# A change to a kernel

A Trainium2 kernel in raw Bass. Each change is traced through the code before it is run; then its result is given, and at the end why.

## The inputs

From the reference program:

~~~python
D_MODEL = 2048
BATCH = 1
SEQ = 256
DEPTH = 1
D_FF = 5632
A_HEADS = 8
A_HEAD_DIM = 128
Q_LORA = 512
KV_LORA = 256
IDX_HEADS = 16
IDX_DIM = 128
TOPK_MAX = 256
Q_BLOCK = 128
B_HEADS = 8
B_HEAD_DIM = 128
CONV_WIDTH = 4
CHUNK = 64
B_WIDTH = B_HEADS * B_HEAD_DIM
D_MIX = A_HEADS * A_HEAD_DIM + B_WIDTH
IN_SPLITS = (Q_LORA, KV_LORA, IDX_DIM, IDX_HEADS, B_WIDTH, B_WIDTH, B_WIDTH, B_WIDTH, B_HEADS, B_HEADS)
D_IN = sum(IN_SPLITS)
DEEPNORM_ALPHA = (2.0 * DEPTH) ** 0.25
DEEPNORM_BETA = (8.0 * DEPTH) ** -0.25
EPS = 1e-6
kernel_name = 'hybrid_dsa_gdn_macaron_block'
~~~

The reference program's inputs, by name, type and shape:

~~~text
x: float32 [1, 256, 2048]
ffn1_w_gate: float32 [1, 2048, 5632]
ffn1_w_up: float32 [1, 2048, 5632]
ffn1_w_down: float32 [1, 5632, 2048]
ln1_g: float32 [1, 2048]
ln1_b: float32 [1, 2048]
w_in: float32 [1, 2048, 5024]
q_norm_g: float32 [1, 512]
kv_norm_g: float32 [1, 256]
w_uq: float32 [1, 512, 8, 128]
w_uk: float32 [1, 8, 128, 256]
w_uv: float32 [1, 8, 256, 128]
w_q_idx: float32 [1, 512, 2048]
k_idx_ln_g: float32 [1, 128]
k_idx_ln_b: float32 [1, 128]
conv_w: float32 [1, 4, 3072]
a_log: float32 [1, 8]
dt_bias: float32 [1, 8]
o_norm_g: float32 [1, 128]
w_out: float32 [1, 2048, 2048]
ln2_g: float32 [1, 2048]
ln2_b: float32 [1, 2048]
ffn2_w_gate: float32 [1, 2048, 5632]
ffn2_w_up: float32 [1, 2048, 5632]
ffn2_w_down: float32 [1, 5632, 2048]
ln3_g: float32 [1, 2048]
ln3_b: float32 [1, 2048]
~~~

## The kernel

This version passes the check below. Parts that the changes do not touch are left out, as marked.

~~~python
from contextlib import ExitStack
import concourse.bass as bass
from concourse import mybir
ALU = mybir.AluOpType
ACT = mybir.ActivationFunctionType
F32 = mybir.dt.float32
F32R = mybir.dt.float32r
I32 = mybir.dt.int32
AX_X = mybir.AxisListType.X
P = 128
BANK = 512
EPS = 1e-6
ALPHA = 2.0 ** 0.25
UNIT_KT = 2
RAW_SLOTS = 8
SPLIT_SLOTS = 3
# ... lines 17 to 21 left out
KB = 1024
# ... lines 23 to 26 left out
def ring_place(u, units, slots):
    if slots != SPLIT_SLOTS:
        return u % slots
    back = {0: 0, 1: 2, 2: 1}[units % slots]
    middle = max(1, units // 2)
    steps_back = min(max(u - middle, 0), back)
    return (u - 2 * steps_back) % slots
class Stream:
# ... lines 35 to 38 left out
        at, loads = 0, [0] * RAW_SLOTS
# ... lines 40 to 48 left out
    def index(self, p, it, u):
        return it * self.phases[p].units + (self.base[p] + u)
# ... lines 51 to 57 left out
    def freed(self, p, it, u, slots):
# ... lines 59 to 66 left out
        else:
            prev = [v for v in range(n) if ring_place(v, n, slots) == s]
            c = prev[-1] - n + 1 if prev else -n
            if not over:
                if p > 0:
                    m = self.phases[p - 1].units
                    prev = [v for v in range(m) if ring_place(v, m, slots) == s]
                    before = prev[-1] - m + 1 if prev else -m
                    c = max(c, before) if self.phases[p].iters > 1 else before
                elif isinstance(it, int) and it == 0:
                    return None
        return it * n + (self.base[p] + c)
def hybrid_block(nc, x, x_t, ffn1_w_gate, ffn1_w_up, ffn1_w_down, ln1_g, ln1_b, w_in, q_norm_g, kv_norm_g,
# ... lines 80 to 83 left out
    KT = D // P
# ... lines 85 to 94 left out
    TAPS = conv_w.shape[1]
    S = T * P
# ... lines 97 to 106 left out
    KU = KT // UNIT_KT
    DOWN_U = FT // UNIT_KT
# ... lines 109 to 111 left out
    F1GU, F1D, WA, WZ, WB, WC, WQI, WUQ, WO, F2GU, F2D = range(11)
    QI_CHUNKS, UQ_CHUNKS, QU = IH * ID // BANK, AH * AD // BANK, QT // UNIT_KT
    st = Stream([
        Phase("ffn1 gate and up", GATE_CHUNKS, 2 * KU, BANK),
        Phase("ffn1 down", OUT_CHUNKS, DOWN_U, BANK),
        Phase("w_in: latents and index key", 1, A_ITERS * KU, A_W),
# ... lines 118 to 120 left out
        Phase("w_q_idx", 1, QI_CHUNKS * QU, BANK),
        Phase("w_uq", 1, UQ_CHUNKS * QU, BANK),
        Phase("w_out", OUT_CHUNKS, KU, BANK),
        Phase("ffn2 gate and up", GATE_CHUNKS, 2 * KU, BANK),
# ... lines 125 to 131 stand in the diff
        def at(name, offset, shape, dt=F32):
            return nc.alloc_sbuf_tensor_at(name, shape, dt, offset=offset)
        def mz(name, kb, shape, dt=F32):
            return at(name, MZ + int(kb * KB), shape, dt)
        raw = at("raw", base, [P, RAW_SLOTS, UNIT_KT, BANK])
        whi = at("whi", base + 32 * KB, [P, SPLIT_SLOTS, UNIT_KT, BANK], F32R)
        wlo = at("wlo", base + 44 * KB, [P, SPLIT_SLOTS, UNIT_KT, BANK], F32R)
        xT = at("xT", base + 56 * KB, [P, KT, 2, S], F32R)
        resid = at("resid", base + 88 * KB, [P, T, D])
        hT = mz("hT", 0, [P, FT, 2, S], F32R)
        edge = mz("edge", 16, [P, EDGES, 2, UNIT_KT, BANK], F32R)
# ... lines 143 to 146 left out
        qkvT = mz("qkvT", 0, [P, CONV_TILES, S])
        zab = mz("zab", 24, [P, T, Z_COLS])
        lat = mz("lat", 90.5, [P, T, A_COLS])
        xs = mz("xs", 40, [P, 4, S + TAPS - 1])
# ... lines 151 to 157 left out
        th = mz("th", 66.5, [P, 4, S])
# ... lines 159 to 162 left out
        cqT = mz("cqT", 90.5, [P, QT, 2, S], F32R)
        ckv = mz("ckv", 58.5, [P, T, KR])
        ckvT = mz("ckvT", 60.5, [P, RT, S])
        kidxT = mz("kidxT", 62.5, [P, S])
# ... lines 167 to 181 left out
        qidxT = at("qidxT", base + 56 * KB, [P, IH, S])
        qT = at("qT", base + 72 * KB, [P, AH, S])
        wuk = at("wuk", base + 80 * KB, [P, RT, AH, AD])
        sel = mz("sel", 12, [P, T, S])
        ndist_i = mz("ndist_i", 12, [P, T, S], I32)
# ... lines 187 to 228 left out
        acc0 = psum("acc0", [P, 2, BANK])
        acc1 = psum("acc1", [P, 2, BANK])
# ... lines 231 to 238 left out
        sem = Sems()
        raw_loaded = [sem(f"raw_loaded{i}") for i in range(RAW_SLOTS)]
        hi_done, lo_done, unit_used = sem("hi_done"), sem("lo_done"), sem("unit_used")
        acc0a_done = sem("acc0a_done")
        acc0_free = [sem("acc0a_free"), sem("acc0b_free")]
        acc1_free = [sem("acc1a_free"), sem("acc1b_free")]
# ... lines 245 to 247 left out
        def load_unit(sp, p, it, u, src):
            s = ring_place(u, st.phases[p].units, RAW_SLOTS)
            free = st.freed(p, it, u, RAW_SLOTS)
            if free is not None:
                wait(sp, lo_done, free)
# ... lines 253 to 275 left out
        def split_hi(act, p, it, u):
# ... lines 277 to 279 left out
            act.wait_ge(raw_loaded[r], st.loaded(p, it, u))
            if free is not None:
                wait(act, unit_used, free)
            act.activation(hi[:, s, :, 0:w], raw[:, r, :, 0:w], ACT.Copy).then_inc(hi_done, 1)
        def split_lo(dve, p, it, u):
# ... lines 285 to 287 left out
            dve.wait_ge(hi_done, st.index(p, it, u + 1))
            dve.tensor_tensor(lo[:, s, :, 0:w], raw[:, r, :, 0:w], hi[:, s, :, 0:w].bitcast(F32),
                              ALU.subtract).then_inc(lo_done, 1)
        def token_mm(pe, p, it, u, acc, half, stat, kt0, first, last):
# ... lines 292 to 294 left out
            for k in range(UNIT_KT):
                kt = kt0 + k
# ... lines 297 to 302 left out
        def unit_mm(pe, p, it, u, acc, free, n_chunk, moving, stat, kt0, first, last, a_done=None):
            n = st.phases[p].units
            s = ring_place(u, n, SPLIT_SLOTS)
            pe.wait_ge(lo_done, st.index(p, it, u + 1))
            for half in range(2):
                if first and n_chunk is not None:
                    wait(pe, free[half], n_chunk)
                if moving == "w":
                    ins = token_mm(pe, p, it, u, acc, half, stat, kt0, first, last)
                else:
                    for c in range(2):
                        cols = slice((2 * half + c) * P, (2 * half + c) * P + P)
                        o = acc[:, half, c * S:c * S + S]
                        for k in range(UNIT_KT):
                            hi, lo = stat[:, kt0 + k, 0, :], stat[:, kt0 + k, 1, :]
                            end = last and k == UNIT_KT - 1
                            pe.matmul(o, whi[:, s, k, cols], hi, start=first and k == 0 and c == 0,
                                      stop=False, skip_group_check=True)
                            pe.matmul(o, whi[:, s, k, cols], lo, start=False, stop=False,
                                      skip_group_check=True)
                            ins = pe.matmul(o, wlo[:, s, k, cols], hi, start=False, stop=end,
                                            skip_group_check=True)
                if half == 0 and last and a_done is not None:
                    ins.then_inc(a_done, 1)
            ins.then_inc(unit_used, 1)
        def exit_units(pe, p, stat, by_tile, entry):
            n, it = st.phases[p].units, st.phases[p].iters - 1
            for half in range(2):
                for u in range(n - by_tile, n):
                    if half == 0:
                        pe.wait_ge(lo_done, st.index(p, it, u + 1))
# ... lines 334 to 336 left out
                    if half == 1:
                        ins.then_inc(unit_used, 1)
                if half == 0:
                    ins.then_inc(acc0a_done, 1)
        def halves(bank):
            return bank.rearrange("p (k s) -> p k s", k=2)
# ... lines 343 to 358 left out
        def tile_to_xT_pe(pe, e, q, t):
# ... lines 360 to 363 left out
            pe.wait_ge(sem("ln_out"), 2 * OUT_CHUNKS * (e - 1) + NORM_ORDER.index((q, t)) + 1)
# ... lines 365 to 368 left out
        def tile_to_xT_act(act, e, q, t):
            act.wait_ge(sem("xT_ps"), quarter_of(e, q, t))
            act.activation(xT[:, 4 * q:4 * q + 4, 0, t * P:t * P + P],
                           quarter_bank(q, t).rearrange("p (k s) -> p k s", k=4), ACT.Copy).then_inc(sem("xT_hi"), 1)
# ... lines 373 to 379 left out
        def entry_units(pe, e, p):
            def half_unit(v, half):
                c, k = ENTRY[v]
                pe.wait_ge(lo_done, st.index(p, 0, v + 1))
                pe.wait_ge(sem("xT_lo"), 4 + quarter_of(e, k // 2, half))
                if k == 0:
                    pe.wait_ge((acc0_free, acc1_free)[c][half], (n0, n1)[c][p])
                ins = token_mm(pe, p, 0, v, (acc0, acc1)[c], half, xT, 2 * k, k == 0, k == KU - 1)
                if half == 1:
                    ins.then_inc(unit_used, 1)
                elif c == 0 and k == KU - 1:
                    ins.then_inc(acc0a_done, 1)
# ... lines 392 to 455 left out
        def first_hi(act, kt, landed, done):
            act.wait_ge(landed, 16)
            act.activation(xT[:, kt, 0, :], x_raw[:, kt, :], ACT.Copy).then_inc(done, 1)
        def to_xT_act(act, q):
            if q == 0:
                first_hi(act, slice(0, UNIT_KT), sem("x_first"), sem("xT_hi_first"))
                split_first_hi(act)
                split_hi(act, F1GU, 0, 1)
                first_hi(act, slice(UNIT_KT, 4), sem("x_loaded0"), sem("xT_hi"))
                return
            first_hi(act, slice(4 * q, 4 * q + 4), sem(f"x_loaded{q}"), sem("xT_hi"))
# ... lines 467 to 474 left out
        def to_xT_dve(dve, q):
            if q == 0:
                first_lo(dve, slice(0, UNIT_KT), sem("xT_hi_first"), 1, sem("xT_lo_first"))
                split_first_lo(dve)
                split_lo(dve, F1GU, 0, 1)
                first_lo(dve, slice(UNIT_KT, 4), sem("xT_hi"), 1, sem("xT_lo"))
                return
            first_lo(dve, slice(4 * q, 4 * q + 4), sem("xT_hi"), q + 1, sem("xT_lo"))
# ... lines 483 to 494 left out
        def norm_columns(dve, e, t, cols, done):
            dve.wait_ge(sem("ln_rstd"), T * e + t + 1)
            dve.wait_ge(sem("ln_gains"), 32 * (e + 1))
            dve.scalar_tensor_tensor(out=resid[:, t, cols], in0=resid[:, t, cols], scalar=mv[:, t, 0:1],
                                     in1=ln_g[:, cols], op0=ALU.subtract, op1=ALU.mult).then_inc(sem("ln_mid"), 1)
            dve.wait_ge(sem("ln_mid"), done)
            dve.scalar_tensor_tensor(out=resid[:, t, cols], in0=resid[:, t, cols], scalar=rstd[:, t:t + 1],
                                     in1=ln_b[:, cols], op0=ALU.mult, op1=ALU.add).then_inc(sem("ln_out"), 1)
# ... lines 503 to 539 left out
        def split_first_hi(act):
            for k, (landed, done) in enumerate(((sem("raw_first"), sem("first_split")), (raw_loaded[0], hi_done))):
                act.wait_ge(landed, 16)
                act.activation(whi[:, 0, k, :], raw[:, 0, k, :], ACT.Copy).then_inc(done, 1)
# ... lines 544 to 548 left out
        def first_unit_mm(pe):
            for k in range(UNIT_KT):
                pe.wait_ge((sem("first_split"), lo_done)[k], 2 - k)
# ... lines 552 to 558 left out
            ins.then_inc(unit_used, 1)
# ... lines 560 to 582 left out
        def hT_pe(pe, f, c):
            for half in range(2):
                pe.wait_ge(acc1_free[half], c + n1[GU[f]])
# ... lines 586 to 590 left out
        def hT_act(act, f, c):
            act.wait_ge(sem("hT_ps"), c + f * GATE_CHUNKS)
            act.activation(hT[:, bass.ds(4 * (c - 1), 4), 0, :], tp_pair(0), ACT.Copy).then_inc(sem("hT_hi"), 1)
# ... lines 594 to 598 left out
        def gate_times_up(dve, f, c):
            dve.wait_ge(unit_used, st.index(GU[f], c, 0))
            for t in range(T):
                dve.wait_ge(acc0_free[t], c + n0[GU[f]])
                dve.tensor_tensor(gated[:, t], gated[:, t], acc1[:, t], ALU.mult).then_inc(acc1_free[t], 1)
# ... lines 604 to 638 left out
        def ffn_act(act, f, last):
            def gate_up(c, prev):
# ... lines 641 to 643 left out
                for u in range(LEAD if prev or f == 0 else ENTRY_SPLITS, 2 * KU + LEAD):
# ... lines 645 to 649 left out
                    if u == gate_read:
                        act.wait_ge(unit_used, st.index(GU[f], c, gate_read - 1))
                        if prev or f > 0:
                            act.wait_ge(sem("hT_ps"), c + f * GATE_CHUNKS)
                        act.activation(gated[:], acc0[:], ACT.Tanh, scale=0.5).then_inc(sem("tanh_gate"), 1)
# ... lines 655 to 666 left out
        def resid_add(dve, p, c, scale, in_phase, t):
            cols = bass.ds(c * BANK, BANK)
            if t == 0:
                dve.wait_ge(acc0a_done, c + (n0[p] + 1))
            else:
                dve.wait_ge(unit_used, st.index(p, c, in_phase))
            dve.scalar_tensor_tensor(out=resid[:, t, cols], in0=acc0[:, t], scalar=scale,
                                     in1=resid[:, t, cols], op0=ALU.mult, op1=ALU.add)\
               .then_inc(acc0_free[t], 1)
        def resid_stats(dve, p, c, t):
            dve.wait_ge(acc0_free[t], c + (n0[p] + 1))
# ... lines 678 to 692 left out
        def ffn_dve(dve, f, last):
            def gate_up(c, prev):
# ... lines 695 to 699 left out
                for u in range(LEAD if prev or f == 0 else ENTRY_SPLITS, 2 * KU + LEAD):
# ... lines 701 to 705 left out
                    if u == gate_read:
                        dve.wait_ge(sem("tanh_gate"), c + (f * GATE_CHUNKS + 1))
                        for t in range(T):
                            dve.scalar_tensor_tensor(out=gated[:, t], in0=gated[:, t], scalar=1.0, in1=acc0[:, t],
                                                     op0=ALU.add, op1=ALU.mult).then_inc(acc0_free[t], 1)
# ... lines 711 to 806 left out
        def mixer_pool(pool):
            pool.wait_ge(unit_used, st.index(WA, 0, 0))
# ... lines 809 to 813 left out
            pool.wait_ge(unit_used, st.index(WZ, 0, 0))
            pool.memset(xs[:, :, 0:TAPS - 1], 0.0).then_inc(sem("xs_th_free"), 1)
            pool.wait_ge(sem("lat_ss"), 2 * T)
            pool.wait_ge(sem("k_mv"), T)
            pool.tensor_scalar(rs[:, 0], ss[:, 0], 1.0 / QR, EPS, ALU.mult, ALU.add).then_inc(sem("lat_rs"), 1)
            pool.tensor_scalar(rs[:, 1], ss[:, 1], 1.0 / KR, EPS, ALU.mult, ALU.add).then_inc(sem("lat_rs"), 1)
            pool.tensor_scalar(rs[:, 2], kmv[:, :, 1], EPS, None, ALU.add).then_inc(sem("lat_rs"), 1)
# ... lines 821 to 872 left out
            for lvl in range(1, LEVELS + 1):
# ... lines 874 to 884 left out
                if lvl == 1:
                    pool.wait_ge(unit_used, st.index(WQI, 0, 0))
# ... lines 887 to 891 left out
            pool.iota(ndist_i[:], pattern=[[-P, T], [1, S]], base=0, channel_multiplier=-1).then_inc(sem("ndist"), 1)
# ... lines 893 to 908 left out
            for t in range(T):
                ro = sm("ro")[:, t]
                pool.wait_ge(sem("o_ms"), t + 1)
                pool.tensor_scalar(ro, sm("sso")[:, t], EPS, None, ALU.add).then_inc(sem("o_r"), 1)
# ... lines 913 to 915 left out
            pool.wait_ge(unit_used, st.index(WO, 2, 0))
# ... lines 917 to 920 left out
        def score_bank(i):
            return halves(tp[:, (i + 2) % 4])
        def kT_bank(pair):
            return halves((acc0, acc1)[pair // 2][:, pair % 2])
        def att_first(h):
            return acc0[:, h // 4, (h % 4) * P:(h % 4) * P + P]
        def att_second(h):
            return halves(tp[:, h // 2])[:, h % 2, :]
        def o_bank(h):
            return (acc0[:, 0], acc0[:, 1], tp[:, 2], tp[:, 3])[h % 4][:, 0:S]
        def all_heads(acc):
            return acc[:].rearrange("p b (h c) -> p (b h) c", h=4)
        def yT_banks(q):
            return (acc1[:], tp[:, 0:2])[q].rearrange("p b (k s) -> p (b k) s", k=2)
        def z_of(t):
            return zab[:, t, 0:BW].rearrange("p (h d) -> p h d", d=BD)
        def mixer_act(act):
            def read_tile(p, c, units, dst, t, col0=0):
                if t == 0:
                    act.wait_ge(acc0a_done, c + (n0[p] + 1))
                else:
                    act.wait_ge(unit_used, st.index(p, c, units))
                w = st.phases[p].width
                act.activation(dst[:, t, bass.ds(c * w + col0, w)], acc0[:, t, 0:w], ACT.Copy)\
                   .then_inc(acc0_free[t], 1)
            def read_latents(c, t):
                act.wait_ge(unit_used, st.index(WA, 0, (KU + 4, 2 * KU)[c]))
                act.activation(lat[:, t, c * A_W:c * A_W + A_W], (acc0, acc1)[c][:, t, 0:A_W], ACT.Copy)\
                   .then_inc((acc0_free, acc1_free)[c][t], 1)
# ... lines 950 to 953 left out
            entry_splits_act(act, 1, WA)
            for u in range(ENTRY_SPLITS, 2 * KU + LEAD):
                split_hi(act, WA, 0, u)
                if u in (13, 14):
                    read_latents(0, u - 13)
# ... lines 959 to 965 stand in the diff
                               accum_out=ss[:, 1, t:t + 1]).then_inc(sem("lat_ss"), 1)
            for u in range(LEAD, KU):
                split_hi(act, WZ, 0, u)
                if u in (2, 3):
                    read_latents(1, u - 2)
                if u in (4, 5):
                    latent_squares(u - 4)
# ... lines 973 to 998 stand in the diff
                qkv_chunk(c, True)
            act.wait_ge(sem("lat_norm"), 3 * T)
            def square_group(g):
# ... lines 1002 to 1004 left out
                if g < 4:
                    act.activation(group(ktok, *GROUPS[g]), heads4(token_bank(g)), ACT.Copy).then_inc(sem("ktok"), 1)
            for c in range(C_ITERS):
                for u in range(LEAD, KU + LEAD):
                    i = c * KU + u
                    split_hi(act, WC, c, u)
                    if i == 2:
                        act.wait_ge(sem("lat_ps"), 1)
                        act.activation(cqT[:, :, 0, :], tp_pair(0), ACT.Copy).then_inc(sem("cqT_hi"), 1)
                    if i == 3:
                        act.activation(ckvT[:], halves(tp[:, 2]), ACT.Copy).then_inc(sem("latT"), 1)
                        act.activation(kidxT[:], tp[:, 3, 0:S], ACT.Copy).then_inc(sem("latT"), 1)
# ... lines 1017 to 1032 left out
                    if 13 <= i < 17:
                        n = i - 13
                        act.wait_ge(sem("v_ps"), n + 1)
                        act.activation(group(vb, *GROUPS[n]), heads4(v_bank(n)), ACT.Copy).then_inc(sem("vtok"), 1)
# ... lines 1037 to 1040 left out
                    if 17 <= i < 21:
# ... lines 1042 to 1044 left out
                        act.activation(kbT[:, n % 2], heads4(kbT_bank(n)), ACT.Copy).then_inc(sem("kbT"), 1)
                    if u >= KU:
                        read_tile(WC, c, KU, zab, u - KU)
            def x_first(t):
                act.wait_ge(sem("x0_ps"), t + 1)
                act.activation(xinv[:, t], heads8(x_bank(t)), ACT.Copy).then_inc(sem("x0"), 1)
            x_first(0)
            for w in range(LATENT_UNITS):
# ... lines 1053 to 1055 left out
                if u % QU == QU - 1:
                    j, dst = u // QU, (qidxT if p == WQI else qT)
                    for half in range(2):
                        if half == 0:
                            act.wait_ge(acc0a_done, n0[p] + j + 1)
                        else:
                            act.wait_ge(unit_used, st.index(p, 0, u + 1))
                        act.activation(dst[:, 4 * j + 2 * half:4 * j + 2 * half + 2, :], halves(acc0[:, half]),
                                       ACT.Copy).then_inc(acc0_free[half], 1)
                if w == 0:
                    x_first(1)
                for m in items_behind(w):
                    lvl, kind, t = item(m)
                    if kind == 0:
                        act.wait_ge(sem("t1_ps"), T * (lvl - 1) + t + 1)
                        rows = slice(0, P) if lvl <= LEVELS else LOWER
                        act.activation(t1[rows, t], heads8(x_bank(t)[rows]), ACT.Copy).then_inc(sem("t1"), 1)
                    if kind == 2:
                        act.wait_ge(sem("x_ps"), T * (lvl - 1) + t + 1)
                        rows = slice(0, P) if lvl < LEVELS else UPPER
                        act.activation(xinv[rows, t], heads8(x_bank(t)[rows]), ACT.Copy).then_inc(sem("x_up"), 1)
                if w % 2:
                    split_hi(act, p, 0, u + LEAD)
                if 1 <= w < 5:
                    t, cols = (w - 1) // 2, slice(BANK * ((w - 1) % 2), BANK * ((w - 1) % 2) + BANK)
                    act.wait_ge(acc0_free[t], n0[WQI])
                    wait(act, sem("z"), w - 2)
                    act.activation(thz[:, w % 2], zab[:, t, cols], ACT.Tanh, scale=0.5).then_inc(sem("thz"), 1)
# ... lines 1084 to 1089 left out
            for pair in range(AH // 2):
                act.wait_ge(sem("kT_ps"), pair + 1)
                act.activation(kT[:, 2 * pair:2 * pair + 2, :], kT_bank(pair), ACT.Copy).then_inc(sem("kT"), 1)
# ... lines 1093 to 1104 left out
            def values(t):
                act.wait_ge(sem("vatt_ps"), t + 1)
                act.activation(vatt[:, t], all_heads((acc1, acc0)[t]), ACT.Copy).then_inc(sem("vatt"), 1)
# ... lines 1108 to 1113 left out
            for b in range(2):
                four("state", b + 1, b, state, acc1)
            act.wait_ge(sem("o0_ps"), 1)
            act.activation(o_first[:], all_heads(acc0), ACT.Copy).then_inc(sem("o_out"), 1)
            exps(2)
            for b in range(2):
                four("vnew1", b + 1, b, vnew1, acc1)
# ... lines 1121 to 1123 left out
            act.activation(pT0[:, :, 0:P], tp[:, 0:2].rearrange("p b (h q) -> p (b h) q", h=4), ACT.Copy)\
               .then_inc(sem("pT_part0"), 1)
            act.wait_ge(sem("oq_ps"), 1)
            act.activation(o_state[:], all_heads(acc0), ACT.Copy).then_inc(sem("o_out"), 1)
            def second_keys(i):
                act.wait_ge(sem("pT_ps"), i + 1)
                act.activation(pT1[:, SOFTMAX[i][1]], heads4(pT_bank(i, 1)), ACT.Copy).then_inc(sem(f"pT_part{i}"), 1)
            second_keys(1)
            act.wait_ge(sem("o1_ps"), 1)
            act.activation(o_second[:], all_heads(acc1), ACT.Copy).then_inc(sem("o_out"), 1)
            second_keys(2)
            def oT_hi(h):
                act.wait_ge(sem("oT_ps"), h + 1)
                act.activation(xT[:, h, 0, :], o_bank(h), ACT.Copy).then_inc(sem("oT_hi"), 1)
# ... lines 1138 to 1142 left out
            for q in range(2):
                split_hi(act, WO, 0, 3 + q)
                act.wait_ge(sem("yT_ps"), q + 1)
                act.activation(xT[:, AH + 4 * q:AH + 4 * q + 4, 0, :], yT_banks(q), ACT.Copy)\
# ... lines 1147 to 1152 left out
            for u in range(LEAD, KU + SPLIT_SLOTS):
                split_hi(act, WO, OUT_CHUNKS - 1, u)
        def gate_exps(act):
            act.wait_ge(sem("gate_in"), 2)
# ... lines 1157 to 1163 left out
        def mixer_dve(dve):
            entry_splits_dve(dve, 1, WA)
            for u in range(ENTRY_SPLITS, 2 * KU + LEAD):
                split_lo(dve, WA, 0, u)
            key = slice(QR + KR, QR + KR + ID)
# ... lines 1169 to 1175 stand in the diff
                    dve.wait_ge(sem("k_stats"), t + 1)
                    dve.bn_aggr(kmv[:, t], kstats[:, t]).then_inc(sem("k_mv"), 1)
                dve.tensor_scalar(widx[:], lat[:, :, QR + KR + ID:A_COLS], W_SCALE, None, ALU.mult)\
                   .then_inc(sem("widx"), 1)
            def latent_norms(t):
# ... lines 1181 to 1189 left out
                dve.scalar_tensor_tensor(out=lat[:, t, key], in0=lat[:, t, key], scalar=rs[:, 2, t:t + 1],
                                         in1=ki_b[:], op0=ALU.mult, op1=ALU.add).then_inc(sem("lat_norm"), 1)
            for u in range(LEAD, KU + LEAD):
                split_lo(dve, WZ, 0, u)
                if u == 4:
# ... lines 1195 to 1201 stand in the diff
                        dst = qkvT[:, bass.ds(4 * c + j, 1), :].rearrange("p a s -> p (a s)")
                        w = cw[:, tap, bass.ds(4 * c + j, 1)]
                        if step == 0:
                            dve.tensor_scalar(dst, xs[:, j, tap:tap + S], w, None, ALU.mult)\
                               .then_inc(sem("conv_sum"), 1)
                        else:
# ... lines 1208 to 1213 stand in the diff
                                         in1=qkvT[:, bass.ds(4 * c, 4), :], op0=ALU.add, op1=ALU.mult)\
                   .then_inc(sem("xs_th_free"), 1)
            def gate_inputs():
                for t in range(T):
                    dve.wait_ge(acc0_free[t], n0[WB])
                dve.wait_ge(sem("delta_gains"), 48)
                dve.tensor_tensor(sm("xa"), zab[:, :, BW:BW + BH], dtb[:].unsqueeze(1).to_broadcast([P, T, BH]),
                                  ALU.add).then_inc(sem("gate_in"), 1)
                dve.wait_ge(sem("gate_in"), 1)
                dve.scalar_tensor_tensor(out=sm("ax"), in0=sm("xa"), scalar=-1.0, in1=sm("xa"), op0=ALU.mult,
                                         op1=ALU.max).then_inc(sem("gate_in"), 1)
# ... lines 1225 to 1232 stand in the diff
                dve.tensor_scalar(sm("beta"), sm("tb"), 0.5, 0.5, ALU.mult, ALU.add).then_inc(sem("beta"), 1)
# ... lines 1234 to 1242 stand in the diff
                    if u in (5, 6) and not prev:
# ... lines 1244 to 1249 stand in the diff
                qkv_chunk(c, True)
            def sum_group(g):
                i, t, hh = SQ_ORDER[g]
                dve.wait_ge(sem("qk_sq"), g + 1)
                dve.reduce_sum(sm(("rq", "rk")[i])[:, t, G8 * hh:G8 * hh + G8], heads4(sqs[:, g % 2]), AX_X)\
                   .then_inc(sem("qk_ss"), 1)
            def decay_differences(n):
# ... lines 1257 to 1259 left out
                for k in range(G8):
                    h = G8 * hh + k
                    dve.scalar_tensor_tensor(out=dT[:, t, h], in0=sum_bank(n)[:, k * P:k * P + P],
                                             scalar=sm("lk")[:, t, h:h + 1], in1=not_ahead[:],
                                             op0=ALU.subtract, op1=ALU.add).then_inc(sem("dT_diff"), 1)
# ... lines 1265 to 1275 left out
            def kk_times_decay(n):
# ... lines 1277 to 1279 left out
                for rows, cols in ((UPPER, slice(0, P)), (LOWER, LOWER)):
                    heads = slice(G8 * hh, G8 * hh + G8)
                    dve.tensor_tensor(aT[rows, t, heads, 0:cols.stop - cols.start], heads4(v_bank(n))[rows, :, cols],
                                      dT[rows, t, heads, cols], ALU.mult).then_inc(sem("kk_m"), 1)
# ... lines 1284 to 1286 left out
                dve.wait_ge(sem("dT"), n + 1)
                dve.tensor_tensor(group(aiT, t, hh), heads4(sum_bank(n)), group(dT, t, hh), ALU.mult)\
                   .then_inc(sem("qk_m"), 1)
            def y_first(t):
# ... lines 1291 to 1298 stand in the diff
            for c in range(C_ITERS):
                for u in range(LEAD, KU + LEAD):
                    i = c * KU + u
                    split_lo(dve, WC, c, u)
                    if i == 2:
                        conv(B_ITERS - 1, 1, range(0, 2))
                    if i == 3:
                        conv(B_ITERS - 1, 1, range(2, TAPS))
# ... lines 1307 to 1316 left out
                    if i == 12:
                        dve.wait_ge(sem("qk_ss"), SQ_GROUPS)
                        dve.tensor_scalar(two("rq"), two("rq"), 4 * EPS, None, ALU.add).then_inc(sem("qk_r"), 1)
# ... lines 1320 to 1323 left out
                    if i == 14:
                        factors()
                        dve.wait_ge(sem("gc"), 1)
                        dve.scalar_tensor_tensor(out=sm("lk"), in0=sm("lk"), scalar=0.5, in1=sm("gc"), op0=ALU.mult,
                                                 op1=ALU.add).then_inc(sem("gc"), 1)
# ... lines 1329 to 1338 left out
            for w in range(LATENT_UNITS):
# ... lines 1340 to 1344 left out
                for m in items_behind(w):
                    lvl, kind, t = item(m)
                    if kind == 1:
# ... lines 1348 to 1351 left out
                        elif lvl == LEVELS:
# ... lines 1353 to 1360 left out
                if 2 <= w < 10:
                    i = (w - 2) % 4
                    t, cols = i // 2, slice(BANK * (i % 2), BANK * (i % 2) + BANK)
                    if w < 6:
                        dve.wait_ge(sem("thz"), i + 1)
                        dve.scalar_tensor_tensor(out=zab[:, t, cols], in0=thz[:, (i + 1) % 2], scalar=1.0,
                                                 in1=zab[:, t, cols], op0=ALU.add, op1=ALU.mult)\
                           .then_inc(sem("z"), 1)
                    else:
                        dve.wait_ge(sem("z"), i + 1)
                        zt = zab[:, t, cols].rearrange("p (h d) -> p h d", d=BD)
# ... lines 1372 to 1374 left out
            for pair in range(SCORE_ITEMS // T):
                for hh in range(2):
                    for t in range(T):
# ... lines 1378 to 1382 left out
                        else:
                            dve.wait_ge(sem("score_acc"), T * (h - 1) + t + 1)
                            dve.scalar_tensor_tensor(out=dst, in0=src, scalar=w, in1=dst, op0=ALU.mult, op1=ALU.add)\
# ... lines 1386 to 1409 left out
            def logits(t, heads):
                n = (t + 1) * P
                for h in heads:
                    dve.wait_ge(sem("att_ps"), AH // 2 + h // 4 + 1 if t == 0 else h // 2 + 1)
                    slope = 2.0 ** (-8.0 * (h + 1.0) / AH)
                    dve.scalar_tensor_tensor(out=(prob0, prob1)[t][:, h, :], in0=ndist[:, t, 0:n],
                                             scalar=slope / A_SCALE, in1=(att_first, att_second)[t](h)[:, 0:n],
                                             op0=ALU.mult, op1=ALU.add).then_inc(sem("att_z"), 1)
            def select(i):
                t, heads = SOFTMAX[i]
                n, m = (t + 1) * P, heads.stop - heads.start
                prob = (prob0, prob1)[t][:, heads]
# ... lines 1422 to 1431 stand in the diff
                t, heads = SOFTMAX[i]
                n, m = (t + 1) * P, heads.stop - heads.start
                prob = (prob0, prob1)[t][:, heads]
                dve.wait_ge(sem("prob_exp"), EXPS[i])
# ... lines 1436 to 1446 left out
            for b in range(2):
                dve.wait_ge(sem("nkcd_ps"), b + 1)
                dve.tensor_scalar(nkcdT[:, 4 * b:4 * b + 4, :], heads4(acc0[:, b]), -1.0, None, ALU.mult)\
# ... lines 1450 to 1456 left out
            def o_mean_square(t):
                dve.wait_ge(sem("o_sq"), t + 1)
                dve.reduce_sum(sm("co")[:, t], o_squares[:, t], AX_X).then_inc(sem("o_red"), 1)
# ... lines 1460 to 1471 left out
            def oT_lo(h):
                dve.wait_ge(sem("oT_hi"), h + 1)
                dve.tensor_tensor(xT[:, h, 1, :], o_bank(h), xT[:, h, 0, :].bitcast(F32), ALU.subtract)\
# ... lines 1475 to 1482 left out
            for i in (1, 2):
                dve.wait_ge(sem("pT_ps"), i + 1)
                dve.tensor_copy(pT0[:, SOFTMAX[i][1], P:S], heads4(pT_bank(i, 0))).then_inc(sem(f"pT_part{i}"), 1)
# ... lines 1486 to 1489 left out
            dve.tensor_tensor(o_second[:], o_second[:], o_state[:], ALU.add).then_inc(sem("o_sum"), 1)
# ... lines 1491 to 1498 left out
            for q in range(2):
                split_lo(dve, WO, 0, 3 + q)
                dve.wait_ge(sem("y_hi"), q + 1)
                rows = xT[:, AH + 4 * q:AH + 4 * q + 4, :, :]
# ... lines 1503 to 1509 left out
                    split_lo(dve, WO, c, u)
                into_resid(dve, WO, c, 1.0 / ALPHA, KU)
            for u in range(LEAD, KU + SPLIT_SLOTS):
# ... lines 1513 to 1525 stand in the diff
                    pe.transpose(tp_pair(0)[:, k, t * P:t * P + P], lat[:, t, k * P:k * P + P], ident[:])
                for k in range(RT):
                    pe.transpose(halves(tp[:, 2])[:, k, t * P:t * P + P], ckv[:, t, k * P:k * P + P], ident[:])
                ins = pe.transpose(tp[:, 3, t * P:t * P + P], lat[:, t, QR + KR:QR + KR + ID], ident[:])
            ins.then_inc(sem("lat_ps"), 1)
            def token_major(g):
                i, t, hh = SQ_ORDER[g]
                if g < 2:
                    pe.wait_ge(acc1_free[g], n1[F2GU])
# ... lines 1535 to 1548 left out
            def v_tokens(n):
                t, hh = GROUPS[n]
                if n == 0:
                    pe.wait_ge(sem("cqT_lo"), 1)
                    pe.wait_ge(sem("xs_th_free"), B_ITERS + 1)
# ... lines 1554 to 1590 left out
                for k in range(G8):
                    h = G8 * hh + k
                    ins = pe.matmul(sum_bank(n)[:, k * P:k * P + P], kT_of(h, t), qT_of(h, t), start=True, stop=True)
                ins.then_inc(sem("qk_ps"), 1)
# ... lines 1595 to 1601 stand in the diff
                        ins = pe.matmul(x_bank(t)[rows, cols64(h)], yinv[rows, t, h], ident[rows, rows],
                                        start=True, stop=True)
                ins.then_inc(sem("x0_ps"), 1)
            def t1_mm(lvl, t):
# ... lines 1606 to 1641 left out
            for i in range(C_ITERS * KU):
                c, u = i // KU, i % KU
                unit_mm(pe, WC, c, u, acc0, acc0_free, c + n0[WC], "w", xT, 2 * u, u == 0, u == KU - 1, acc0a_done)
# ... lines 1645 to 1684 left out
            for half in range(2):
                pe.wait_ge(acc0_free[half], n0[WO])
# ... lines 1687 to 1801 left out
        def _(sp):
            def load_x_tiles(kt, landed):
                sp.dma_start(x_raw[:, kt, :], x_t[:, kt, :]).then_inc(landed, 16)
            def load_x(q):
                load_x_tiles(slice(UNIT_KT if q == 0 else 4 * q, 4 * q + 4), sem(f"x_loaded{q}"))
            load_x_tiles(slice(0, UNIT_KT), sem("x_first"))
# ... lines 1808 to 1812 left out
            for n, (t, c0, c1) in enumerate(LAST_PIECES):
                sp.wait_ge(sem("ln_out"), 2 * T * OUT_CHUNKS + n + 1)
                cols = slice(c0, c1)
                sp.dma_start(out_v[:, t, cols], resid[:, t, cols]).then_inc(sem("stored"), 16)
# ... lines 1817 to 1819 left out
        def _(pool):
# ... lines 1821 to 1825 left out
            pool.wait_ge(unit_used, st.index(F1D, OUT_CHUNKS - 1, KT // UNIT_KT))
# ... lines 1827 to 1829 left out
            pool.wait_ge(unit_used, st.index(F2D, OUT_CHUNKS - 1, KT // UNIT_KT))
# ... lines 1831 to 1876 left out
~~~

## The check

Each version is built for the chip and then run in the instruction-level simulator with its race detector on. The run must end, and the outputs must be finite and agree with the reference within bounds. A version can fail by a data race, a semaphore race, a deadlock, NaN or inf, wrong values, a read of memory that it has not written, or a refusal by the build. The simulator fills memory that was never written with NaN and refuses most reads of bytes that still belong to an earlier tile. The race detector takes semaphore waits and drains, with what follows from them, as order. Queue order serves between TensorE's matmuls and transposes, except in the row-tile case below; on another engine it does not order a compute instruction's write after an earlier compute instruction's read, whatever the distance. It also counts as data races, when nothing orders them, two engines on one PSUM bank and 32-partition quadrant, reads included; two matmuls from different row tiles of one tiling mode into one bank and quadrant; and two Pool instructions in which different Q7 cores both read or both write the same 16 partitions, the cores being counted from each operand's start partition. A wait on an engine's compute instruction covers its earlier compute instructions. Most reads of SBUF or PSUM bytes last written under another tensor's name are refused, padding included.

## Change 1, to the kernel above

~~~diff
--- before.py
+++ after.py
@@ -125,7 +125,7 @@
         Phase("ffn2 down", OUT_CHUNKS, DOWN_U, BANK),
     ])
     n0 = {F1GU: 0, F1D: 11, WA: 15, WZ: 16, WB: 17, WC: 23, WQI: 26, WUQ: 30, WO: 32, F2GU: 36, F2D: 47}
-    n1 = {F1GU: 0, WA: 11, F2GU: 12}
+    n1 = {F1GU: 0, WA: 11, WB: 12, F2GU: 15}
     with ExitStack() as ctx:
         base = 16512
         MZ = base + 104 * KB
@@ -959,7 +959,7 @@
             squares = squares_room[:]
             def latent_squares(t):
                 act.wait_ge(acc0_free[t], n0[WZ])
-                act.wait_ge(acc1_free[t], n1[F2GU])
+                act.wait_ge(acc1_free[t], n1[WB])
                 act.activation(squares[:, 1024 * t:1024 * t + QR], lat[:, t, 0:QR], ACT.Square,
                                accum_out=ss[:, 0, t:t + 1]).then_inc(sem("lat_ss"), 1)
                 act.activation(squares[:, 1024 * t + QR:1024 * t + QR + KR], lat[:, t, QR:QR + KR], ACT.Square,
@@ -973,26 +973,19 @@
             read_acc0(WZ, 0, KU, zab, C_ITERS * C_W)
             def conv_tanh(c):
                 act.wait_ge(sem("conv_sum"), c * 16 + 16)
+                act.wait_ge(sem("xs_th_free"), c + 1)
                 act.activation(th[:], qkvT[:, bass.ds(4 * c, 4), :], ACT.Tanh, scale=0.5)\
                    .then_inc(sem("qkv_tanh"), 1)
             def qkv_chunk(c, prev):
                 for u in range(LEAD, KU + LEAD):
                     split_hi(act, WB, c, u)
-                    if u == 4 and prev:
+                    if u == 5 and prev:
                         conv_tanh(c - 1)
                     if u == 4 and not prev:
                         gate_exps(act)
                     if u == 6 and not prev:
                         act.wait_ge(sem("gate_act"), 1)
                         act.activation(sm("spl"), sm("ax"), ACT.Ln, bias=1.0).then_inc(sem("gate_act"), 1)
-                act.wait_ge(sem("xs_th_free"), c + 1)
-                for half in range(2):
-                    if half == 0:
-                        act.wait_ge(acc0a_done, c + (n0[WB] + 1))
-                    else:
-                        act.wait_ge(unit_used, st.index(WB, c, KU))
-                    act.activation(xs[:, 2 * half:2 * half + 2, TAPS - 1:], halves(acc0[:, half]), ACT.Copy)\
-                       .then_inc(acc0_free[half], 1)
             qkv_chunk(0, False)
             act.wait_ge(sem("lat_ss"), 2 * T)
             with act.Fori(1, B_ITERS) as c:
@@ -1169,7 +1162,7 @@
             def key_stats():
                 for t in range(T):
                     dve.wait_ge(acc0_free[t], n0[WZ])
-                    dve.wait_ge(acc1_free[t], n1[F2GU])
+                    dve.wait_ge(acc1_free[t], n1[WB])
                 for t in range(T):
                     dve.bn_stats(kstats[:, t], lat[:, t, key]).then_inc(sem("k_stats"), 1)
                 for t in range(T):
@@ -1195,7 +1188,8 @@
                     key_stats()
             dve.wait_ge(sem("cw"), 16)
             def conv(c, half, steps):
-                dve.wait_ge(acc0_free[half], c + (n0[WB] + 1))
+                for bank in range(2):
+                    dve.wait_ge((acc0_free, acc1_free)[half][bank], c + ((n0, n1)[half][WB] + 1))
                 for step in steps:
                     tap = TAPS - 1 - step
                     for j in (2 * half, 2 * half + 1):
@@ -1208,6 +1202,20 @@
                             dve.wait_ge(sem("conv_sum"), c * 16 + 8 * half + 2 * (step - 1) + j % 2 + 1)
                             dve.scalar_tensor_tensor(out=dst, in0=xs[:, j, tap:tap + S], scalar=w, in1=dst,
                                                      op0=ALU.mult, op1=ALU.add).then_inc(sem("conv_sum"), 1)
+            def products_sum(c, j, prev):
+                if j == 0 and prev:
+                    dve.wait_ge(sem("conv_sum"), c * 16)
+                elif j == 0:
+                    dve.wait_ge(sem("xs_th_free"), 1)
+                if j % 2 == 0:
+                    dve.wait_ge(sem("qkv_part"), c * 2 + (j // 2 + 1))
+                elif j == 1:
+                    dve.wait_ge(acc0a_done, c + (n0[WB] + 1))
+                else:
+                    dve.wait_ge(unit_used, st.index(WB, c, KU))
+                bank = halves((acc0, acc1)[j // 2][:, j % 2])
+                dve.tensor_tensor(xs[:, j, TAPS - 1:], bank[:, 0], bank[:, 1], ALU.add)\
+                   .then_inc((acc0_free, acc1_free)[j // 2][j % 2], 1)
             def conv_silu(c):
                 dve.wait_ge(sem("qkv_tanh"), c + 1)
                 dve.scalar_tensor_tensor(out=qkvT[:, bass.ds(4 * c, 4), :], in0=th[:], scalar=1.0,
@@ -1225,8 +1233,8 @@
             def gates():
                 dve.wait_ge(sem("gate_act"), 4)
                 dve.scalar_tensor_tensor(out=sm("sp"), in0=sm("xa"), scalar=0.0, in1=sm("spl"), op0=ALU.max,
-                                         op1=ALU.add).then_inc(sem("gate_mid"), 1)
-                dve.wait_ge(sem("gate_mid"), 1)
+                                         op1=ALU.add).then_inc(sem("gate_in"), 1)
+                dve.wait_ge(sem("gate_in"), 3)
                 dve.scalar_tensor_tensor(out=sm("g"), in0=sm("sp"), scalar=-1.0,
                                          in1=alog[:].unsqueeze(1).to_broadcast([P, T, BH]), op0=ALU.mult,
                                          op1=ALU.mult).then_inc(sem("g"), 1)
@@ -1234,9 +1242,9 @@
             def qkv_chunk(c, prev):
                 for u in range(LEAD, KU + LEAD):
                     split_lo(dve, WB, c, u)
-                    if u == 2 and prev:
+                    if u == 3 and prev:
                         conv(c - 1, 1, range(TAPS))
-                    if u == 5 and prev:
+                    if u == 6 and prev:
                         conv_silu(c - 1)
                     if u == 3 and not prev:
                         gate_inputs()
@@ -1244,6 +1252,8 @@
                         latent_norms(u - 5)
                     if u == 8 and not prev:
                         gates()
+                for j in range(4):
+                    products_sum(c, j, prev)
                 conv(c, 0, range(TAPS))
             qkv_chunk(0, False)
             with dve.Fori(1, B_ITERS) as c:
@@ -1291,8 +1301,8 @@
                 dve.wait_ge(sem("kk_m"), 4 * (t + 1))
                 dve.tensor_tensor(yinv[:, t], aT[:, t, :, 0:HALF],
                                   pair_quarter[:, 0].unsqueeze(1).to_broadcast([P, BH, HALF]), ALU.mult)\
-                   .then_inc(sem("pairs"), 1)
-                dve.wait_ge(sem("pairs"), t + 1)
+                   .then_inc(sem("y0"), 1)
+                dve.wait_ge(sem("y0"), 2 * t + 1)
                 dve.tensor_tensor(yinv[:, t], ident_quarter[:].unsqueeze(1).to_broadcast([P, BH, HALF]),
                                   yinv[:, t], ALU.subtract).then_inc(sem("y0"), 1)
             dve.wait_ge(sem("masks"), MASKS)
@@ -1422,10 +1432,10 @@
                 dve.wait_ge(sem("sel"), T)
                 dve.wait_ge(sem("att_z"), AH * t + heads.stop)
                 dve.tensor_tensor(prob, prob, sel[:, t, 0:n].unsqueeze(1).to_broadcast([P, m, n]), ALU.add)\
-                   .then_inc(sem("att_sel"), 1)
-                dve.wait_ge(sem("att_sel"), i + 1)
+                   .then_inc(sem("att_max"), 1)
+                dve.wait_ge(sem("att_max"), 2 * i + 1)
                 dve.reduce_max(amax[:, t, heads], prob, AX_X).then_inc(sem("att_max"), 1)
-                dve.wait_ge(sem("att_max"), i + 1)
+                dve.wait_ge(sem("att_max"), 2 * i + 2)
                 dve.tensor_scalar(nmax[:, t, heads], amax[:, t, heads], -A_SCALE, None, ALU.mult)\
                    .then_inc(sem("att_nmax"), 1)
             def normalise(i):
@@ -1513,13 +1523,29 @@
                 split_lo(dve, WO, OUT_CHUNKS - 1, u)
             exit_tiles(dve, 1, WO, 1.0 / ALPHA)
         def mixer_pe(pe):
+            def qkv_unit(c, u):
+                s = ring_place(u, KU, SPLIT_SLOTS)
+                pe.wait_ge(lo_done, st.index(WB, c, u + 1))
+                for j in range(4):
+                    bank = (acc0, acc1)[j // 2][:, j % 2]
+                    if u == 0:
+                        pe.wait_ge((acc0_free, acc1_free)[j // 2][j % 2], c + (n0, n1)[j // 2][WB])
+                    cols = slice(j * P, j * P + P)
+                    for k in range(UNIT_KT):
+                        kt = UNIT_KT * u + k
+                        pe.matmul(bank, whi[:, s, k, cols], xT[:, kt, :, :], start=u == 0 and k == 0, stop=False,
+                                  skip_group_check=True)
+                        ins = pe.matmul(bank[:, 0:S], wlo[:, s, k, cols], xT[:, kt, 0, :], start=False,
+                                        stop=u == KU - 1 and k == UNIT_KT - 1, skip_group_check=True)
+                    if u == KU - 1 and j < 3:
+                        ins.then_inc(acc0a_done if j == 1 else sem("qkv_part"), 1)
+                ins.then_inc(unit_used, 1)
             entry_units(pe, 1, WA)
             for u in range(KU):
                 unit_mm(pe, WZ, 0, u, acc0, acc0_free, n0[WZ], "w", xT, 2 * u, u == 0, u == KU - 1, acc0a_done)
             with pe.Fori(0, B_ITERS) as c:
                 for u in range(KU):
-                    unit_mm(pe, WB, c, u, acc0, acc0_free, c + n0[WB], "x", xT, 2 * u, u == 0, u == KU - 1,
-                            acc0a_done)
+                    qkv_unit(c, u)
             pe.wait_ge(sem("lat_norm"), 3 * T)
             for t in range(T):
                 for k in range(QT):
@@ -1595,7 +1621,7 @@
             def cols64(h):
                 return slice(h * HALF, h * HALF + HALF)
             def x_first(t):
-                pe.wait_ge(sem("y0"), t + 1)
+                pe.wait_ge(sem("y0"), 2 * t + 2)
                 pe.wait_ge(sem("kbT"), 4)
                 for h in range(BH):
                     for rows in QUARTERS:
~~~

### Trace

1. Hunks in order.
- `n1`: `WB: 12` is added and `F2GU` goes from 12 to 15. These are base counts of `acc1_free`.
- `latent_squares` and `key_stats`: the wait target becomes `n1[WB]`.
- ACT `qkv_chunk`: the copies of `acc0` into `xs` are removed, `conv_tanh` moves to u == 5 and gains a `xs_th_free` wait.
- `conv`: waits on two banks of `acc0_free` or `acc1_free`.
- `products_sum`: new DVE adds from `acc0` and `acc1` into `xs`, with `qkv_part`, `acc0a_done` and `unit_used`.
- `gates`, `y_first`, `select`: `gate_mid`, `pairs` and `att_sel` are folded into `gate_in`, `y0` and `att_max`.
- DVE `qkv_chunk`: `conv` at u == 3, `conv_silu` at u == 6, four `products_sum` at the end.
- PE: `qkv_unit` replaces `unit_mm` for WB; `x_first` waits for `y0` at `2 * t + 2`.

2. Is `n1[WB] = 12` right? F1GU has `n1` 0 and WA 11, so eleven gate chunks each give `acc1_free[t]` one increment, in `gate_times_up`. `read_latents(1, t)` gives one more. The value is 12 when WB begins, and `latent_squares` and `key_stats` need exactly that latent read. The base is right.

3. Does `qkv_unit` place its sums correctly? At u = 0, k = 0, `start` covers the 512-column bank, so the later `wlo` matmul into `bank[:, 0:S]` finds its bits set and adds. Columns 0 to 255 hold whi·hi + wlo·hi, columns 256 to 511 hold whi·lo. Each bank holds one group, and 512 fp32 fill 2 KiB exactly. Row and column tiles are full, and kt runs 0,1 to 14,15 over eight units. The values are sound.

4. Do the finish signals match? In the last unit j = 0 raises `qkv_part` to 2c+1, j = 1 raises `acc0a_done`, j = 2 raises `qkv_part` to 2c+2, and j = 3 raises `unit_used`. `products_sum` waits for `c * 2 + (j // 2 + 1)`, which is 2c+1 and 2c+2. For c = 0, 3 and 5 that is 1/2, 7/8 and 11/12. `acc0a_done` is 18, 21 and 23 at those chunks, following `n0[WB] + 1 + c`. All agree.

5. Is `xs` safe to overwrite? The old ACT wait on `xs_th_free` was for the pad memset and for `th`. Now at c = 0 DVE waits `xs_th_free >= 1`, the memset. For c > 0 it waits `conv_sum >= 16c`, which covers all sixteen taps of chunk c-1. `conv` then waits both banks of its half to c + 18 for `acc0_free` or c + 13 for `acc1_free`, so the adds have landed. For `th`, `conv_tanh(c)` waits `xs_th_free >= c + 1`: one memset and c silus, hence silu(c-1) is past its read. At c = 5 this is 6. Those waits close the reuse.

6. Can the moves deadlock? DVE reaches `conv(c-1, 1)` at u = 3 without needing PE beyond its split slots, ACT's tanh at u = 5 follows it, and the silu at u = 6 follows tanh. The next chunk's `pe.wait_ge` on four banks is met by the four adds that follow the splits, whose slots PE has already released. No cycle is visible.

7. Merged semaphores. `gate_in` goes 1, 2, then 3 at `sp`; ACT asks for 2, met before. `y0` goes 1, 2 for t = 0 and 3, 4 for t = 1; DVE waits 1 and 3, PE 2 and 4. `att_max` goes 2i+1 and 2i+2, matching its waits. All printed increments come from DVE alone, so no mixing appears.

8. Is the new add legal? `dve.tensor_tensor(xs[...], bank[:, 0], bank[:, 1], ALU.add)` takes both tensor inputs from PSUM. The Trainium skill's PSUM page says a VectorE instruction may have only one PSUM tensor input; given two, trn2 reads the second as zero and reports nothing. On the chip whi·lo would be lost, a small precision loss. Other printed DVE operations pair PSUM with SBUF, as in `gated[:, t] * acc1[:, t]`. Whether the builder refuses is not visible. A refusal would precede everything else.

9. Is `n1[F2GU] = 15` right? WB's trips: 3 × 1024 columns at 512 each is 6, and `n0` goes from 17 to 23, also 6. `products_sum` with j = 2 and j = 3 raises `acc1_free[0]` and `acc1_free[1]` once per trip. After WB each is 12 + 6 = 18. The table says 15, so every wait from this base is three increments weak. The remaining mixer reads of `acc1` that are printed signal other semaphores (such as `vatt`, `state`, `o_out`), so they do not raise the count.

10. First consumer, `token_major(g)`: `pe.wait_ge(acc1_free[g], n1[F2GU])` passes at 15, after trip c = 2, while the adds for c = 5 still read `acc1`. `acc0_free >= 23`, waited for by the first WC unit, covers j = 0 and 1 of c = 5 but not j = 2, 3. A WC unit's `lo_done` wait may cover them, if its split follows the adds on DVE; the placement of `token_major` is left out. This place stays possible, not proven.

11. Second consumer, FFN2, with f = 1. At chunk c the prior value is 17 + c. `hT_pe` does `pe.wait_ge(acc1_free[half], c + n1[GU[f]])` for the product of chunk c-1, which is the increment to 18 + c. With 15 + c, c = 1 asks for 16, already exceeded by 18. By this wait alone PE could transpose `gated` while DVE is still writing `gated * acc1`. c = 5 asks 20, reached after chunk 1's product; c = 10 asks 25, reached after chunk 6's.

12. Does another wait supply that order? `tanh_gate` orders only the gate half, and `unit_used` is PE's own count. `gate_times_up(c)` starts after PE finishes chunk c-1. Later `lo_done` values can order DVE's product before some later PE units, but the up matmuls' bank wait and the transposes were built on `acc1_free`. The exact position of `hT_pe` among units is in left-out lines. The up group's first write to `acc1` has the same weak base through its `free` wait. The product has a matching completion increment that PE no longer really waits for.

13. Weighing. Two faults: the two-PSUM-input add, which could end the build, and the base 15 where 18 increments occur. The weak waits perhaps leave PE and DVE unordered on `acc1` at `token_major`. Weak waits cannot hang, and a race is met before the output comparison. The forecast is a data race, with a refusal of the two PSUM operands as the main alternative.

Verdict before the run: it fails with a data race (chance of passing: 4 in 100).

### Result

The version was refused by the build.

~~~text
AssertionError: tensor_tensor: in0 and in1 cannot both be in PSUM; an instruction reads at most one non-scalar input from PSUM (copy one to SBUF first)
  line 1869, in _: mixer_dve(dve)
  line 1258, in mixer_dve: qkv_chunk(0, False)
  line 1256, in qkv_chunk: products_sum(c, j, prev)
  line 1217, in products_sum: dve.tensor_tensor(xs[:, j, TAPS - 1:], bank[:, 0], bank[:, 1], ALU.add)\
~~~

## Trying a fix

Step 8 found it: line 1217 gives `bank[:, 0]` and `bank[:, 1]` as in0 and in1, both PSUM. One half must reach SBUF first; `xs` already holds room, with a wait before the add. Step 9's base must also become 12 + 6 = 18.

~~~diff
--- before.py
+++ after.py
@@ -126,5 +126,5 @@
     ])
     n0 = {F1GU: 0, F1D: 11, WA: 15, WZ: 16, WB: 17, WC: 23, WQI: 26, WUQ: 30, WO: 32, F2GU: 36, F2D: 47}
-    n1 = {F1GU: 0, WA: 11, WB: 12, F2GU: 15}
+    n1 = {F1GU: 0, WA: 11, WB: 12, F2GU: 18}
     with ExitStack() as ctx:
         base = 16512
@@ -1215,5 +1215,7 @@
                     dve.wait_ge(unit_used, st.index(WB, c, KU))
                 bank = halves((acc0, acc1)[j // 2][:, j % 2])
-                dve.tensor_tensor(xs[:, j, TAPS - 1:], bank[:, 0], bank[:, 1], ALU.add)\
+                dve.tensor_copy(xs[:, j, TAPS - 1:], bank[:, 0]).then_inc(sem("xs_copy"), 1)
+                dve.wait_ge(sem("xs_copy"), c * 4 + (j + 1))
+                dve.tensor_tensor(xs[:, j, TAPS - 1:], xs[:, j, TAPS - 1:], bank[:, 1], ALU.add)\
                    .then_inc((acc0_free, acc1_free)[j // 2][j % 2], 1)
             def conv_silu(c):
~~~

The add now has one PSUM input, and the count of `xs_copy` orders the copy before it. Each bank is still released by the add, after both reads. Base 18 equals 12 plus six trips. New risks are one more semaphore and four register waits. The refusal may also have hidden a complaint about `qkv_unit`, whose moving operand has two free dimensions and whose output has one. A pass is likelier than not. Chance of passing: 70 in 100.

The patched version passed the check.

The run confirms that the two-operand form was the refused fault and that `qkv_unit` builds with its two-dimensional moving operand; the patched version was not run on a chip. It cures the fault and keeps the wide matmuls, at the price of one DVE copy and one wait per bank and a semaphore. ACT could make the copy instead. The base of 18 was not tested alone, so no run shows that 15 races.

## Why change 1 failed

The deciding rule is that a VectorE instruction takes at most one tensor input from PSUM. The Trainium skill's page "PSUM — Partial Sum Buffer" gives it, and the builder enforces it before any schedule exists. Before the change, ACT copies filled `xs`, each with one PSUM input, and TensorE itself added all the products, so no instruction had to join two PSUM halves.

The trace in hindsight. Step 8 found the cause, then wrote "Whether the builder refuses is not visible". Step 13 ranked the refusal as "the main alternative" behind a race that it had not fully placed. The check's own list includes a refusal by the build, and the skill page that step 8 cited does not allow this pair of operands. Step 8 itself said that a refusal would precede everything else, and the illegal operands stand on every schedule. Those facts called for a forecast of a refusal by the build, so the verdict of a data race was wrong.

Steps 9 to 12 named a second fault, `n1` with `F2GU: 15`. The count holds: 12 before WB plus six trips of one increment per bank gives 18. The patched version has 18 and passes. The race with 15 was never run, because the failing version was not built and the patch mended both places together.

To carry over. When a change adds a VectorE instruction with two tensor inputs, check that at most one of them lies in PSUM; a per-partition scalar does not count. If both do, rank the build's refusal above any race, since it is met before anything runs.
